# A change to a kernel

A Trainium2 kernel in Tile. Each change is traced through the code before it is run; then its result is given, and at the end why.

## The inputs

From the reference program:

~~~python
D_MODEL = 1024
BATCH = 1
SEQ = 1024
DEPTH = 1
DEC_BATCH = 8
DEC_SEQ = 16
PAST_LEN = 512
CHUNK = 64
N_HEADS = 8
HEAD_DIM = 64
ATTN_WIDTH = N_HEADS * HEAD_DIM
POOL_WINDOWS = (2, 4, 8, 16)
N_POOL_GROUPS = len(POOL_WINDOWS)
POOL_WIDTH = D_MODEL // 2
POOL_GROUP = POOL_WIDTH // N_POOL_GROUPS
POOL_STATE = max(POOL_WINDOWS) - 1
D_FF = 2816
CONV_WIDTH = 3
Q_BLOCK = 128
EPS = 1e-6
IN_WIDTH = 3 * ATTN_WIDTH + POOL_WIDTH + 2 * D_MODEL
kernel_name = "stick_breaking_pool_hybrid_stream_step"
_drawn_inputs = setup_inputs
def setup_inputs(seed: int = 0) -> dict:
    key = jax.random.key(seed)
    ks = jax.random.split(key, 24)
    f32 = jnp.float32
    nrm = lambda k, shape, scale: jax.random.normal(k, shape, f32) * scale
    return {
        "x_prompt": nrm(ks[0], (BATCH, SEQ, D_MODEL), 1.0),
        "x_sample": nrm(ks[1], (DEC_BATCH, DEC_SEQ, D_MODEL), 1.0),
        "cache_k": nrm(ks[2], (DEPTH, DEC_BATCH, PAST_LEN, N_HEADS, HEAD_DIM), 1.0),
        "cache_v": nrm(ks[3], (DEPTH, DEC_BATCH, PAST_LEN, N_HEADS, HEAD_DIM), 1.0),
        "state_pool": nrm(ks[4], (DEPTH, DEC_BATCH, POOL_STATE, POOL_WIDTH), 1.0),
        "state_conv": nrm(ks[5], (DEPTH, DEC_BATCH, CONV_WIDTH - 1, 2 * D_FF), 1.0),
        "norm_mix": 1.0 + nrm(ks[6], (DEPTH, D_MODEL), 0.02),
        "w_in": nrm(ks[7], (DEPTH, D_MODEL, IN_WIDTH), D_MODEL ** -0.5),
        "w_a": nrm(ks[8], (DEPTH, ATTN_WIDTH, D_MODEL), ATTN_WIDTH ** -0.5),
        "w_b": nrm(ks[9], (DEPTH, POOL_WIDTH, D_MODEL), POOL_WIDTH ** -0.5),
        "pool_w": nrm(ks[10], (DEPTH, N_POOL_GROUPS, POOL_GROUP, POOL_GROUP), POOL_GROUP ** -0.5),
        "pool_scale": 1.0 + nrm(ks[11], (DEPTH, POOL_WIDTH), 0.02),
        "w_o": nrm(ks[12], (DEPTH, D_MODEL, D_MODEL), D_MODEL ** -0.5),
        "norm_ffn": 1.0 + nrm(ks[13], (DEPTH, D_MODEL), 0.02),
        "w_up": nrm(ks[14], (DEPTH, D_MODEL, 2 * D_FF), D_MODEL ** -0.5),
        "conv_w": nrm(ks[15], (DEPTH, CONV_WIDTH, 2 * D_FF), CONV_WIDTH ** -0.5),
        "conv_b": nrm(ks[16], (DEPTH, 2 * D_FF), 0.01),
        "w_down": nrm(ks[17], (DEPTH, D_FF, D_MODEL), D_FF ** -0.5),
        "norm_final": 1.0 + nrm(ks[18], (D_MODEL,), 0.02),
    }
def setup_inputs(seed=0):
    import zlib
    import numpy as np
    out = dict(_drawn_inputs(seed))
    spreads = {}
    factors = {'norm_mix': 2.73,
     'pool_scale': 5.954,
     'norm_ffn': 7.404,
     'conv_b': 28.674,
     'norm_final': 24.298,
     'cache_k': 3.725}
    for name, (base, spread) in spreads.items():
        noise = np.random.default_rng([zlib.crc32(name.encode()), seed]).standard_normal(out[name].shape)
        drawn = base * np.exp(spread * noise) if base else spread * noise
        out[name] = __import__('jax').numpy.asarray(drawn.astype(out[name].dtype))
    for name, factor in factors.items():
        out[name] = (out[name] * factor).astype(out[name].dtype)
    return out
~~~

## The kernel

This version passes the check below. Parts that the changes do not touch are left out, as marked.

~~~python
from contextlib import ExitStack
import concourse.bass as bass
import concourse.tile as tile
from concourse import mybir
from concourse.masks import make_identity
from concourse._compat import with_exitstack
F32 = mybir.dt.float32
F32R = mybir.dt.float32r
BF16 = mybir.dt.bfloat16
AF = mybir.ActivationFunctionType
ALU = mybir.AluOpType
PSUM = bass.MemoryType.PSUM
DRAM = bass.MemoryType.DRAM
P = 128
D = 1024
SEQ = 1024
NB = 8
NS = 16
PAST = 512
HD = 64
AW = 512
DFF = 2816
NU = DFF // P
POOLW = (2, 4, 8, 16)
PST = 15
T = P + SEQ
NT = T // P
KD = D // P
CH = 384
NCH = T // CH
EPS = 1e-6
BIG = -(2.0 ** 100)
SCALE = HD ** -0.5
# ... lines 34 to 42 left out
):
# ... lines 44 to 49 left out
    def f32(ap):
        return ap.bitcast(F32)
    def mk_pool(name, side=None, space=None, stack=ctx):
        kw = dict(name=name, bufs=1)
        if space is not None:
            kw["space"] = space
        if side is not None:
            kw["side"] = side
        if space != DRAM:
            kw["reuse_waits"] = "tile"
        return stack.enter_context(tc.tile_pool(**kw))
    dram = mk_pool("dram", space=DRAM)
    cp = mk_pool("consts", "left")
    wp = mk_pool("weights", "left")
    sp_tb = [dram.tile([P, T], F32, name=f"sp_tb{c}") for c in range(KD)]
    sp_ga = [dram.tile([P, T], F32, name=f"sp_ga{c}") for c in range(KD)]
    sp_at = [dram.tile([P, SEQ], F32, name=f"sp_at{c}") for c in range(4)]
    ident = cp.tile([P, P], F32, name="ident")
# ... lines 68 to 97 stand in the diff
    w_in3 = w_in2.rearrange("(k p) c -> p k c", p=P)
    w_a3 = w_a[0].rearrange("(k p) c -> p k c", p=P)
# ... lines 100 to 107 stand in the diff
        pe.matmul(ps, lhsT=ll, rhs=rh, start=False, stop=stop)
    xp2 = x_prompt[0]
    xs3 = x_sample.rearrange("b t d -> t b d")
    def load_rows(dst, t, p2d, s3d):
        sync.dma_start(dst, s3d if t == 0 else p2d[(t - 1) * P:t * P, :])
    def store_rows(src, t, p2d, s3d):
        sync.dma_start(s3d if t == 0 else p2d[(t - 1) * P:t * P, :], src)
    def rms(pp, xt, gb, out, nm):
        ssq = pp.tile([P, 1], F32, tag="ssq", bufs=4, name=f"ssq_{nm}")
        act.activation(out, xt, AF.Square, accum_out=ssq)
        rs = pp.tile([P, 1], F32, tag="rs", bufs=4, name=f"rs_{nm}")
# ... lines 119 to 129 stand in the diff
        for k in range(nk):
            mm3(ps, hi[:, k, col:col + P], lo[:, k, col:col + P], th[:, k, o:o + n], tl[:, k, o:o + n],
                k == 0, k == nk - 1)
    def weave(main, fill):
        tm = sum(c for c, _ in main)
        tf = sum(c for c, _ in fill)
        am = af = 0.0
        i = 0
        for c, fn in main:
            fn()
            am += c
            while i < len(fill) and (af + 0.5 * fill[i][0]) * tm <= am * tf:
                fill[i][1]()
                af += fill[i][0]
                i += 1
        for _, fn in fill[i:]:
            fn()
    s_ps = ExitStack()
    psp = mk_pool("ps", space=PSUM, stack=s_ps)
    ZT = ("z", 3)
    TT = ("tp", 2)
    def pj(n, nm):
        return psp.tile([P, n], F32, tag="pj", bufs=2, name=nm)
    s_h = ExitStack()
    hp = mk_pool("hT", "right", stack=s_h)
    hTh = hp.tile([P, KD, T], F32R, name="hTh")
    hTl = hp.tile([P, KD, T], F32R, name="hTl")
    SB = PST * NB
    UZ = SB + P
    UP = UZ + PST
    UL = UP + SEQ
    CORD = (1, 2, 0)
    def chunk_parts(ps, c, dst, off_s, off_p):
        if c == 0:
            return [(dst[:, off_s:off_s + P], ps[:, 0:P]), (dst[:, off_p:off_p + CH - P], ps[:, P:CH])]
# ... lines 165 to 176 left out
    def norm_in(t):
# ... lines 178 to 181 left out
        xn = p1.tile([P, D], F32, tag="xn", bufs=3, name=f"xn{t}")
# ... lines 183 to 185 left out
        ps = pj(CH, f"u{g}_{c}")
        proj(ps, wt, 0, hTh, hTl, KD, c * CH)
        for d_, s_ in chunk_parts(ps, c, U[g], SB, UP):
# ... lines 189 to 192 left out
    for g in (3, 2):
        wu[g] = load_col(w_in3, 3 * AW + g * P, f"wu{g}")
# ... lines 195 to 198 left out
    wu[1] = load_col(w_in3, 3 * AW + P, "wu1")
    raw = p1.tile([P, KD, P], F32, name="wu0_r")
    wu[0] = (p1.tile([P, KD, P], F32R, name="wu0_h"), p1.tile([P, KD, P], F32R, name="wu0_l"))
    sync.dma_start(raw, w_in3[:, :, 3 * AW:3 * AW + P])
    act.copy(wu[0][0], raw)
# ... lines 204 to 209 stand in the diff
    for g in (3, 2, 1):
        u_unit(g, 2, wu[g])
    u_unit(0, 1, wu[0])
    u_unit(0, 2, wu[0])
    ps = psp.tile([P, 4], F32, tag="tp", bufs=2, name="tr_psrow")
    pe.transpose(ps, psrow, ident[:4, :4])
    dve.tensor_copy(pscale, ps)
    for g in (3, 2, 1, 0):
        pool.memset(U[g][:, UZ:UP], 0.0)
        ps = psp.tile([P, 120], F32, tag="tp", bufs=2, name=f"tr_sp{g}")
        pe.transpose(ps, spool[:, g * P:(g + 1) * P], ident[:120, :120])
# ... lines 221 to 257 left out
        ps = psp.tile([P, 2, P], F32, tag="av", bufs=1, name=f"tr_u{g}")
# ... lines 259 to 274 left out
        tbs[c8] = p1.tile([P, T], F32, tag="tb", bufs=3, name=f"tb{c8}")
# ... lines 276 to 280 left out
    def branch_b(c8):
        if c8 % 2 == 0:
            wbs[c8 // 2] = load_w(lambda r: [(r, w_b3[:, :, c8 * P:c8 * P + 2 * P])], [4, 2 * P], f"wb{c8}")
        tb = tbs[c8]
        for c in range(NCH):
            ps = psp.tile([P, CH], F32, tag="z", bufs=3, name=f"bb{c8}_{c}")
            proj(ps, wbs[c8 // 2], (c8 % 2) * P, pmh, pml, 4, c * CH)
            cs = slice(c * CH, (c + 1) * CH)
# ... lines 289 to 301 left out
    for c8 in range(KD):
        branch_b(c8)
        if c8 + 3 < KD:
            gate_b(c8 + 3)
    s1.close()
    s_u.close()
    s_samp = ExitStack()
    smp = mk_pool("samp", "left", stack=s_samp)
    qs_h = smp.tile([P, 4, P], F32R, name="qs_h")
    qs_l = smp.tile([P, 4, P], F32R, name="qs_l")
# ... lines 312 to 317 stand in the diff
    vview = (v_prompt[0, 0].rearrange("t h d -> t (h d)"), v_sample[0].rearrange("b t h d -> t b (h d)"))
    state = {}
    def qkv_units(p):
        units = []
# ... lines 322 to 346 stand in the diff
                for half in range(2):
                    ks = slice(half * 4, half * 4 + 4)
# ... lines 349 to 356 stand in the diff
                hi, lo = cell["kv"][k // 4]
# ... lines 358 to 364 stand in the diff
            store_rows(st[:, 0:P], t, kview[0][:, ps_], kview[1][:, :, ps_])
            store_rows(st[:, P:2 * P], t, vview[0][:, ps_], vview[1][:, :, ps_])
            if t == 0:
                pool.tensor_copy(vs[:, ps_], st[:, P:2 * P])
# ... lines 369 to 396 stand in the diff
            proj(ps, wt, 0, hTh, hTl, KD, c * CH)
            act.copy(ga[:, c * CH:(c + 1) * CH], ps)
        return [(3.9, lambda c=c: unit(c)) for c in range(NCH)]
    def gate_a_finish(cs):
        for c8 in cs:
# ... lines 402 to 410 stand in the diff
        act.activation(ev, ev, AF.Exp, scale=-1.0)
        act.activation(ev, ev, AF.Ln, bias=1.0)
        dve.scalar_tensor_tensor(ev, z, 0.0, ev, ALU.max, ALU.add)
        init = 0.0 if prev is None else prev[:, 0:1]
        dve.tensor_tensor_scan(Sv[:, ::-1], ev[:, ::-1], ev[:, ::-1], init, ALU.add, ALU.bypass)
        dve.tensor_tensor(ev, z, Sv, ALU.subtract)
        if outs is None:
            act.activation(ev, ev, AF.Exp)
        else:
            for dst, sl in outs:
                act.activation(ev[:, sl] if dst is None else dst, ev[:, sl], AF.Exp)
# ... lines 422 to 428 stand in the diff
        chunks = []
        def chunk(i, b0, nb, last):
            w = nb * P
            qc = slice(i * P, (i + 1) * P)
            kc = slice(b0 * P, b0 * P + w)
# ... lines 434 to 445 stand in the diff
            n = i + 1
            parts = [(0, n)] if n <= 4 else [(n - n // 2, n // 2), (0, n - n // 2)]
            for k, (b0, nb) in enumerate(parts):
                chunks.append((4 * (nb * P * 0.833 + 100) / 1000,
                               lambda i=i, b0=b0, nb=nb, k=k: chunk(i, b0, nb, k == 0)))
        nk = 2 * sb + 2
        cell = {}
        def tr(kb):
            diag = kb == nk - 2
            tp = psp.tile([P, 512], F32, tag="tp", bufs=2, name=f"tr_a{p}_{hh}_{sb}_{kb}")
# ... lines 456 to 463 left out
            ah = p2.tile([P, 512], F32R, tag="ah", bufs=2, name=f"ah{p}_{hh}_{sb}_{kb}")
            al = p2.tile([P, 512], F32R, tag="al", bufs=2, name=f"al{p}_{hh}_{sb}_{kb}")
            split(ah[:, :n], al[:, :n], tp[:, :n])
            cell[kb] = (ah, al, n, diag)
        def avm(kb):
            if "av" not in cell:
                cell["av"] = psp.tile([P, 2 * P], F32, tag="av", bufs=1, name=f"av{p}_{hh}_{sb}")
            av = cell["av"]
            ah, al, n, diag = cell.pop(kb)
            for j in range(2):
                v2 = vhl[:, kb + j, hh].rearrange("p a b -> p (a b)")
                dst = av[:, P:2 * P] if (diag and j == 1) else av
# ... lines 476 to 478 left out
            if kb == 0:
                if (p, sb) not in ats:
                    ats[p, sb] = p2.tile([P, 2 * P], F32, tag="at", bufs=2, name=f"at{p}_{sb}")
                at = ats[p, sb]
# ... lines 483 to 489 left out
        for k, kb in enumerate(kbs):
# ... lines 491 to 494 left out
            pieces.append((0.6, piece))
        pieces.append((0.4, lambda: avm(kbs[-1])))
        return chunks, pieces
    def zip_lists(a, b):
# ... lines 499 to 501 left out
        for i, x in enumerate(a):
            out.append(x)
            while j < nb_ and (j + 1) * na <= (i + 1) * nb_:
                out.append(b[j])
                j += 1
# ... lines 507 to 530 stand in the diff
    mh12 = m12p.tile([P, KD, C2], F32R, name="mh12")
    ml12 = m12p.tile([P, KD, C2], F32R, name="ml12")
    s_at = ExitStack()
# ... lines 534 to 649 stand in the diff
        if b > 0:
            main.append((1.0, lambda b=b: s_tr(b - 1)))
        if b + 1 < NB:
            for p in range(4):
# ... lines 654 to 671 stand in the diff
    al0 = p4.tile([P, 4, CH], F32R, name="al0")
    for p in range(4):
        atr = p4.tile([P, 2 * P], F32, tag="atr0", bufs=2, name=f"atr0_{p}")
# ... lines 675 to 696 stand in the diff
    sync.dma_start(gffn, norm_ffn[0:1, :].to_broadcast([P, D]))
    def conv_prep():
        vrow = p5.tile([44, 4, P], F32, name="vrow")
        for j in range(3):
            sync.dma_start(vrow[:, j, :], conv_w[0, j].rearrange("(m p) -> m p", p=P))
        sync.dma_start(vrow[:, 3, :], conv_b[0].rearrange("(m p) -> m p", p=P))
        ps = psp.tile([P, 4, 44], F32, tag="tp", bufs=2, name="tr_vrow")
        for j in range(4):
            pe.transpose(ps[:, j, :], vrow[:, j, :], ident[:44, :44])
# ... lines 706 to 745 stand in the diff
    EL = EP + SEQ
    gts = {}
    def up_unit(m):
        cc = []
        for s_ in range(2):
            u = s_ * NU + m
            wt = load_col(w_up3, u * P, f"wup{u}")
            E = p6.tile([P, EL], F32, tag="E", bufs=3, name=f"E{u}")
            C = p6.tile([P, T], F32, tag="C", bufs=3, name=f"C{u}")
            pool.memset(E[:, EZ:EP], 0.0)
# ... lines 756 to 762 stand in the diff
                    proj(ps, wt, 0, mh12, ml12, KD, (c - 1) * CH)
                for d_, s2_ in chunk_parts(ps, c, E, 16, EP):
                    act.copy(d_, s2_)
                act.activation(C[:, cs], ps, AF.Identity, scale=convp[:, 2, u:u + 1], bias=convp[:, 3, u:u + 1])
            for tap, sh in ((1, 1), (0, 2)):
                wv = convp[:, tap, u:u + 1]
                dve.scalar_tensor_tensor(C[:, 0:P], E[:, 16 - 8 * sh:EZ - 8 * sh], wv, C[:, 0:P], ALU.mult, ALU.add)
                dve.scalar_tensor_tensor(C[:, P:T], E[:, EP - sh:EL - sh], wv, C[:, P:T], ALU.mult, ALU.add)
            pool.tensor_copy(convo[:, u, 0:16], E[:, P:EZ])
            pool.tensor_copy(convo[:, u, 16:18], E[:, EL - 2:EL])
            cc.append(C)
        act.activation(cc[0], cc[0], AF.Gelu_apprx_tanh)
        dve.tensor_tensor(cc[0], cc[0], cc[1], ALU.mult)
        gh = p6.tile([P, T], F32R, tag="gh", bufs=3, name=f"gh{m}")
        gl = p6.tile([P, T], F32R, tag="gl", bufs=3, name=f"gl{m}")
        split(gh, gl, cc[0])
        gts[m] = (gh, gl)
    def final_norm(t):
        yo = p6.tile([P, D], F32, tag="C", bufs=3, name=f"yo{t}")
        rms(p6, x1[t], gfin, yo, f"y{t}")
        store_rows(yo, t, y_prompt[0], y_sample.rearrange("b t d -> t b d"))
    def down_group(ms, last=False):
# ... lines 785 to 804 stand in the diff
            act.copy(st[:, :n, :], ps[:, :n, :])
            c0 = (s_ * NU + m0) * P
            sync.dma_start(conv_sample[0, :, :, c0:c0 + n * P].rearrange("b j c -> j b c"), st[0:16, :n, :])
# ... lines 808 to 813 stand in the diff
            down_group([NU - 4, NU - 3])
    conv_rows(0)
    conv_rows(1)
    gfin = p6.tile([P, D], F32, tag="E", bufs=3, name="gfin")
    sync.dma_start(gfin, norm_final.rearrange("(o d) -> o d", o=1).to_broadcast([P, D]))
    down_group([NU - 2, NU - 1], last=True)
_INS = ['x_prompt', 'x_sample', 'cache_k', 'cache_v', 'state_pool', 'state_conv',
# ... lines 821 to 827 left out
def kernel(**inputs):
    import numpy as _np
    import concourse.bacc as _bacc
# ... lines 831 to 837 stand in the diff
        arrays[f"in_{name}_dram"] = a
        args.append(nc.dram_tensor(f"in_{name}_dram", a.shape, _mybir.dt.from_np(a.dtype), kind="ExternalInput").ap())
    for i, (shape, dtype) in enumerate(_OUTS):
        dt = _mybir.dt.from_np(_np.dtype(dtype))
        args.append(nc.dram_tensor(f"out_{i}_dram", shape, dt, kind="ExternalOutput").ap())
# ... lines 843 to 846 left out
~~~

## The check

Each version is built for the chip and then run in the instruction-level simulator with its race detector on. The run must end, and the outputs must be finite and agree with the reference within bounds. A version can fail by a data race, a semaphore race, a deadlock, NaN or inf, wrong values, a read of memory that it has not written, or a refusal by the build. The simulator fills memory that was never written with NaN and refuses most reads of bytes that still belong to an earlier tile. Tile gives a tile its slot at its first write; tiles of one tag take their slots in the order in which the code first writes them, while other ready work may be reordered; a deadlock over slots is found when the kernel is built.

## Change 1, to the kernel above

~~~diff
--- before.py
+++ after.py
@@ -68,30 +68,22 @@
     make_identity(nc, ident)
     ident16 = cp.tile([P, P], BF16, name="ident16")
     make_identity(nc, ident16)
-    mask = cp.tile([P, P], BF16, name="mask")
-    pool.memset(mask, 0.0)
-    pool.affine_select(out=mask, in_=mask, pattern=[[-1, P]], compare_op=ALU.is_gt,
-                       fill=BIG, base=0, channel_multiplier=1)
-    rep16 = cp.tile([16, P], BF16, name="rep16")
-    for h in range(8):
-        pool.tensor_copy(rep16[:, h * 16:(h + 1) * 16], ident16[:16, :16])
     neg_half = cp.tile([P, 1], F32, name="neg_half")
     pool.memset(neg_half, -0.5)
-    wcnt = cp.tile([P, 4, 16], F32, name="wcnt")
-    for g, w in enumerate(POOLW):
-        for j in range(w - 1):
-            pool.memset(wcnt[:, g, j:j + 1], 1.0 / (j + 1))
     pscale = cp.tile([P, 4], F32, name="pscale")
     def split(hi, lo, src):
         act.copy(hi, src)
         dve.tensor_tensor(lo, src, f32(hi), ALU.subtract)
-    def load_w(srcs, shape, name):
+    def load_w(srcs, shape, name, on_pool=False):
         raw = wp.tile([P] + shape, F32, tag="raw", bufs=2, name=f"{name}_r")
         hi = wp.tile([P] + shape, F32R, tag="hi", bufs=3, name=f"{name}_h")
         lo = wp.tile([P] + shape, F32R, tag="lo", bufs=3, name=f"{name}_l")
         for dst, src in srcs(raw):
             sync.dma_start(dst, src)
-        act.copy(hi, raw)
+        if on_pool:
+            pool.tensor_scalar(hi, raw, 1.0, None, ALU.mult)
+        else:
+            act.copy(hi, raw)
         pool.tensor_tensor(lo, raw, f32(hi), ALU.subtract)
         return hi, lo
     w_in2 = w_in[0]
@@ -100,8 +92,8 @@
     w_b3 = w_b[0].rearrange("(k p) c -> p k c", p=P)
     w_o3 = w_o[0].rearrange("(k p) c -> p k c", p=P)
     w_up3 = w_up[0].rearrange("(k p) c -> p k c", p=P)
-    def load_col(w3, c0, name):
-        return load_w(lambda r: [(r, w3[:, :, c0:c0 + P])], [KD, P], name)
+    def load_col(w3, c0, name, on_pool=False):
+        return load_w(lambda r: [(r, w3[:, :, c0:c0 + P])], [KD, P], name, on_pool)
     def mm3(ps, lh, ll, rh, rl, start, stop):
         pe.matmul(ps, lhsT=lh, rhs=rh, start=start, stop=False)
         pe.matmul(ps, lhsT=lh, rhs=rl, start=False, stop=False)
@@ -119,11 +111,13 @@
         pool.tensor_scalar(rs, ssq, 1.0 / D, EPS, ALU.mult, ALU.add)
         pool.tensor_tensor(rs, rs, neg_half, ALU.pow)
         dve.scalar_tensor_tensor(out, xt, rs, gb, ALU.mult, ALU.mult)
-    def to_T(tag, xn, th, tl, o, nm):
+    def to_T(tag, xn, th, tl, o, nm, pin=False):
         for j in range(2):
             ps = psp.tile([P, 4, P], F32, tag=tag[0], bufs=tag[1], name=f"tr_{nm}_{j}")
             for k in range(4):
-                pe.transpose(ps[:, k, :], xn[:, (4 * j + k) * P:(4 * j + k + 1) * P], ident)
+                ins = pe.transpose(ps[:, k, :], xn[:, (4 * j + k) * P:(4 * j + k + 1) * P], ident)
+                if pin and j == 0 and k == 0:
+                    tc.keep_in_program_order(ins)
             split(th[:, 4 * j:4 * j + 4, o:o + P], tl[:, 4 * j:4 * j + 4, o:o + P], ps)
     def proj(ps, wt, col, th, tl, nk, o, n=CH):
         hi, lo = wt
@@ -204,6 +198,17 @@
     pool.tensor_tensor(wu[0][1], raw, f32(wu[0][0]), ALU.subtract)
     for t in (1, 2, 0):
         norm_in(t)
+    mask = cp.tile([P, P], BF16, name="mask")
+    pool.memset(mask, 0.0)
+    pool.affine_select(out=mask, in_=mask, pattern=[[-1, P]], compare_op=ALU.is_gt,
+                       fill=BIG, base=0, channel_multiplier=1)
+    rep16 = cp.tile([16, P], BF16, name="rep16")
+    for h in range(8):
+        pool.tensor_copy(rep16[:, h * 16:(h + 1) * 16], ident16[:16, :16])
+    wcnt = cp.tile([P, 4, 16], F32, name="wcnt")
+    for g, w in enumerate(POOLW):
+        for j in range(w - 1):
+            pool.memset(wcnt[:, g, j:j + 1], 1.0 / (j + 1))
     sync.dma_start(spool, state_pool[0].rearrange("b j c -> j b c"))
     sync.dma_start(psrow, pool_scale[0].rearrange("(m p) -> m p", p=P))
     u_unit(1, 1, wu[1])
@@ -312,6 +317,7 @@
     ks_h = smp.tile([P, 4, P], F32R, name="ks_h")
     ks_l = smp.tile([P, 4, P], F32R, name="ks_l")
     vs = smp.tile([P, AW], F32, name="vs")
+    asmp = smp.tile([P, 4, P], F32, name="asmp")
     s2 = ExitStack()
     p2 = mk_pool("p2", "left", stack=s2)
     kview = (k_prompt[0, 0].rearrange("t h d -> t (h d)"), k_sample[0].rearrange("b t h d -> t b (h d)"))
@@ -322,25 +328,30 @@
         cell = {}
         def q_unit(c):
             if c == 0:
-                qh = p2.tile([P, SEQ], F32R, tag="qh", bufs=2, name=f"qh{p}")
+                qd = [p2.tile([P, SEQ], F32R, tag=f"qd{i}", bufs=2, name=f"qd{i}_{p}") for i in range(2)]
                 ql = p2.tile([P, SEQ], F32R, tag="ql", bufs=2, name=f"ql{p}")
-                kh = p2.tile([P, SEQ], F32R, tag="kh", bufs=2, name=f"kh{p}")
-                kl = p2.tile([P, SEQ], F32R, tag="kl", bufs=2, name=f"kl{p}")
+                kk = [p2.tile([P, SEQ], F32R, tag=f"kk{i}", bufs=2, name=f"kk{i}_{p}") for i in range(2)]
                 vhl = p2.tile([P, NT - 1, 2, 2, HD], F32R, tag="vhl", bufs=2, name=f"vhl{p}")
-                state[p] = (qh, ql, kh, kl, vhl)
-                cell["q"] = load_col(w_in3, p * P, f"wq{p}")
-            qh, ql = state[p][:2]
+                state[p] = (qd, ql, kk, vhl)
+                cell["q"] = load_col(w_in3, p * P, f"wq{p}", True)
+            qd, ql = state[p][:2]
             ps = pj(CH, f"q{p}_{c}")
             proj(ps, cell["q"], 0, hTh, hTl, KD, c * CH)
+            o0, n, src = 0, CH, ps
             if c == 0:
-                parts = [(ps[:, 0:P], qs_h[:, p, :], qs_l[:, p, :]),
-                         (ps[:, P:CH], qh[:, 0:CH - P], ql[:, 0:CH - P])]
+                act.activation(qs_h[:, p, :], ps[:, 0:P], AF.Copy, scale=SCALE)
+                dve.scalar_tensor_tensor(qs_l[:, p, :], ps[:, 0:P], SCALE, f32(qs_h[:, p, :]),
+                                         ALU.mult, ALU.subtract)
+                n, src = CH - P, ps[:, P:CH]
             else:
-                o = c * CH - P
-                parts = [(ps, qh[:, o:o + CH], ql[:, o:o + CH])]
-            for s_, h_, l_ in parts:
-                act.activation(h_, s_, AF.Copy, scale=SCALE)
-                dve.scalar_tensor_tensor(l_, s_, SCALE, f32(h_), ALU.mult, ALU.subtract)
+                o0 = c * CH - P
+            o = slice(o0, o0 + n)
+            for hh in range(2):
+                own = slice(hh * HD, (hh + 1) * HD)
+                oth = slice((1 - hh) * HD, (2 - hh) * HD)
+                act.activation(qd[hh][own, o], src[own], AF.Copy, scale=SCALE)
+                act.activation(qd[hh][oth, o], src[own], AF.Copy, scale=SCALE)
+                dve.scalar_tensor_tensor(ql[own, o], src[own], SCALE, f32(qd[hh][own, o]), ALU.mult, ALU.subtract)
         def kv_unit(t):
             if t == 0:
                 cell["kv"] = []
@@ -349,8 +360,8 @@
                     cell["kv"].append(load_w(
                         lambda r: [(r[:, :, 0, :], w_in3[:, ks, AW + p * P:AW + p * P + P]),
                                    (r[:, :, 1, :], w_in3[:, ks, 2 * AW + p * P:2 * AW + p * P + P])],
-                        [4, 2, P], f"wkv{p}_{half}"))
-            _, _, kh, kl, vhl = state[p]
+                        [4, 2, P], f"wkv{p}_{half}", True))
+            vhl = state[p][3]
             ps = pj(2 * P, f"kv{p}_{t}")
             tk = slice(t * P, (t + 1) * P)
             for k in range(KD):
@@ -358,7 +369,7 @@
                 mm3(ps, hTh[:, k, tk], hTl[:, k, tk],
                     hi[:, k % 4].rearrange("p a b -> p (a b)"), lo[:, k % 4].rearrange("p a b -> p (a b)"),
                     k == 0, k == KD - 1)
-            st = p2.tile([P, 2 * P], F32, tag="kvst", bufs=2, name=f"kvst{p}_{t}")
+            st = p2.tile([P, 2 * P], F32, tag="kvst", bufs=5, name=f"kvst{p}_{t}")
             act.copy(st, ps)
             cell[t] = st
             ps_ = slice(p * P, (p + 1) * P)
@@ -369,28 +380,34 @@
             else:
                 sv = st[:, P:2 * P].rearrange("p (h d) -> p h d", h=2)
                 split(vhl[:, t - 1, :, 0, :], vhl[:, t - 1, :, 1, :], sv)
-            if t > 0:
-                k_tr(t - 1)
-        def k_tr(t):
-            _, _, kh, kl, _ = state[p]
-            tp = psp.tile([P, P], F32, tag="tp", bufs=2, name=f"tr_k{p}_{t}")
-            pe.transpose(tp, cell.pop(t)[:, 0:P], ident)
-            if t == 0:
+        def k_tr(ts_):
+            kk = state[p][2]
+            n = len(ts_) * P
+            tp = psp.tile([P, n], F32, tag="tp", bufs=2, name=f"tr_k{p}_{ts_[0]}")
+            for i, t in enumerate(ts_):
+                pe.transpose(tp[:, i * P:(i + 1) * P], cell.pop(t)[:, 0:P], ident)
+            if ts_[0] == 0:
                 split(ks_h[:, p, :], ks_l[:, p, :], tp)
-            else:
-                o = slice((t - 1) * P, t * P)
-                split(kh[:, o], kl[:, o], tp)
+                return
+            o = slice((ts_[0] - 1) * P, (ts_[0] - 1) * P + n)
+            for hh in range(2):
+                own = slice(hh * HD, (hh + 1) * HD)
+                oth = slice((1 - hh) * HD, (2 - hh) * HD)
+                act.copy(kk[hh][own, o], tp[own])
+                dve.tensor_tensor(kk[hh][oth, o], tp[own], f32(kk[hh][own, o]), ALU.subtract)
         for c in range(NCH):
             units.append((3.9, lambda c=c: q_unit(c)))
         for t in range(NT):
             units.append((2.7, lambda t=t: kv_unit(t)))
-        units.append((0.3, lambda: k_tr(NT - 1)))
+            for ts_, after in (((0,), 1), ((1, 2, 3, 4), 5), ((5, 6, 7, 8), 8)):
+                if t == after:
+                    units.append((0.4, lambda ts_=ts_: k_tr(ts_)))
         return units
     gas = {}
     def gate_a_units(c8):
         def unit(c):
             if c == 0:
-                gas[c8] = (load_col(w_in3, 4 * AW + c8 * P, f"wga{c8}"),
+                gas[c8] = (load_col(w_in3, 4 * AW + c8 * P, f"wga{c8}", True),
                            p2.tile([P, T], F32, tag="ga", bufs=2, name=f"ga{c8}"))
             wt, ga = gas[c8]
             ps = pj(CH, f"ga{c8}_{c}")
@@ -402,9 +419,9 @@
             ga = gas.pop(c8)[1]
             tc.keep_in_program_order(act.activation(ga, ga, AF.Sigmoid))
             sync.dma_start(sp_ga[c8], ga)
-    def break_chain(pp, z, w, prev, tags, nm, outs=None):
-        e = pp.tile([P, tags[2]], F32, tag=tags[0], bufs=tags[3], name=f"e{nm}")
-        S = pp.tile([P, tags[2]], F32, tag=tags[1], bufs=tags[4], name=f"S{nm}")
+    def break_chain(pp, z, w, prev, nm, outs=None):
+        e = pp.tile([P, 512], F32, tag="e", bufs=7, name=f"e{nm}")
+        S = pp.tile([P, 512], F32, tag="S", bufs=3, name=f"S{nm}")
         ev = e[:, :w]
         Sv = S[:, :w]
         act.activation(ev, z, AF.Abs)
@@ -422,7 +439,7 @@
         return e, S
     ats = {}
     def attn_unit(p, sb, hh):
-        qh, ql, kh, kl, vhl = state[p]
+        qd, ql, kk, vhl = state[p]
         hs = slice(hh * HD, (hh + 1) * HD)
         blocks = {}
         prevS = {}
@@ -434,12 +451,11 @@
             nm = f"{p}_{hh}_{i}_{b0}"
             z = psp.tile([P, 512], F32, tag="z", bufs=3, name=f"z{nm}")
             zv = z[:, :w]
-            pe.matmul(zv, lhsT=qh[hs, qc], rhs=kh[hs, kc], start=True, stop=False)
-            pe.matmul(zv, lhsT=qh[hs, qc], rhs=kl[hs, kc], start=False, stop=False)
-            pe.matmul(zv, lhsT=ql[hs, qc], rhs=kh[hs, kc], start=False, stop=not last)
+            pe.matmul(zv, lhsT=qd[hh][:, qc], rhs=kk[hh][:, kc], start=True, stop=False)
+            pe.matmul(zv, lhsT=ql[hs, qc], rhs=kk[hh][hs, kc], start=False, stop=not last)
             if last:
                 pe.matmul(z[:, w - P:w], lhsT=ident16, rhs=mask, start=False, stop=True)
-            e, prevS[i] = break_chain(p2, zv, w, prevS.get(i), ("e", "S", 512, 7, 3), nm)
+            e, prevS[i] = break_chain(p2, zv, w, prevS.get(i), nm)
             for j in range(nb):
                 blocks[i, b0 + j] = e[:, j * P:(j + 1) * P]
         for i in (2 * sb, 2 * sb + 1):
@@ -507,24 +523,132 @@
         return out + b[j:]
     def exp_set():
         tc.keep_in_program_order(nc.scalar.preload_act_table_set("natural_log_exp_and_others"))
+    KA = PAST + NS
+    KL = PAST // 2
+    KR = KA - KL
+    bst = {}
+    qb = []
+    def s_setup():
+        for i in range(2):
+            q_ = p2.tile([P, 2, AW], F32R, tag="ql", bufs=2, name=f"qb{i}")
+            for j in range(2):
+                pool.memset(q_[:, j, :], 0.0)
+            qb.append(q_)
+    def s_load(b):
+        kr = p2.tile([P, 4, AW], F32, tag="vhl", bufs=2, name=f"kr{b}")
+        sync.dma_start(kr, cache_k[0, b].rearrange("(n p) h d -> p n (h d)", p=P))
+        vr = []
+        for i in range(2):
+            v_ = p2.tile([P, 2, AW], F32, tag=f"qd{i}", bufs=2, name=f"vr{b}_{i}")
+            sync.dma_start(v_, cache_v[0, b, 2 * i * P:2 * (i + 1) * P].rearrange("(n p) h d -> p n (h d)", p=P))
+            vr.append(v_)
+        bst[b] = dict(kr=kr, vr=vr)
+    def s_kt(b, p):
+        d_ = bst[b]
+        if p == 0:
+            for hl, src in (("h", ks_h), ("l", ks_l)):
+                d_[hl] = [p2.tile([P, 2, KA], F32R, tag=f"kk{i}", bufs=2, name=f"kt{hl}{b}_{i}") for i in range(2)]
+                for i in range(2):
+                    pool.tensor_copy(d_[hl][i][:, :, PAST:KA],
+                                     f32(src[:, 2 * i:2 * i + 2, :].rearrange("p a (t b) -> p a t b", b=NB)[:, :, :, b]))
+            for j, src in enumerate((qs_h, qs_l)):
+                for hh in range(2):
+                    hs = slice(hh * HD, (hh + 1) * HD)
+                    q_ = qb[b % 2]
+                    sv = f32(src[hs].rearrange("p a (t b) -> p a t b", b=NB)[:, :, :, b])
+                    pool.tensor_copy(q_[hs, j, 0:480].rearrange("p (a s) -> p a s", s=160)[:, :, hh * NS:(hh + 1) * NS],
+                                     sv[:, 0:3, :])
+                    pool.tensor_copy(q_[hs, j, 480 + hh * NS:480 + (hh + 1) * NS], sv[:, 3, :])
+        tp = psp.tile([P, PAST], F32, tag="tp", bufs=2, name=f"tr_kc{b}_{p}")
+        for n in range(4):
+            pe.transpose(tp[:, n * P:(n + 1) * P], d_["kr"][:, n, p * P:(p + 1) * P], ident)
+        split(d_["h"][p // 2][:, p % 2, :PAST], d_["l"][p // 2][:, p % 2, :PAST], tp)
+    def s_qk(b):
+        d_ = bst[b]
+        d_["tail"] = p2.tile([P, NS, NB], F32, tag="kvst", bufs=5, name=f"atail{b}")
+        pool.memset(d_["tail"], 0.0)
+        prev = None
+        for n in (1, 0):
+            w = KR if n else KL
+            z = psp.tile([P, KR], F32, tag="z", bufs=3, name=f"zs{b}_{n}")
+            kc = slice(KL, KA) if n else slice(0, KL)
+            for p in range(4):
+                pc = slice(p * P, (p + 1) * P)
+                mm3(z[:, :w], qb[b % 2][:, 0, pc], qb[b % 2][:, 1, pc],
+                    d_["h"][p // 2][:, p % 2, kc], d_["l"][p // 2][:, p % 2, kc], p == 0, n == 0 and p == 3)
+            outs = None
+            if n == 1:
+                pe.matmul(z[:, KL:KR], lhsT=rep16, rhs=mask[:16, :16], start=False, stop=True)
+                outs = [(None, slice(0, KL)), (d_["tail"][:, :, b], slice(KL, KR))]
+            d_[n], prev = break_chain(p2, z[:, :w], w, prev, f"s{b}_{n}", outs)
+    def s_tr(b):
+        d_ = bst[b]
+        a3 = p2.tile([P, 4, P], F32, tag="ah", bufs=2, name=f"a3_{b}")
+        a3t = p2.tile([P, P], F32, tag="kvst", bufs=5, name=f"a3t_{b}")
+        tp = psp.tile([P, 4, P], F32, tag="tp", bufs=2, name=f"tr_as{b}")
+        tq = psp.tile([P, P], F32, tag="tp", bufs=2, name=f"tr_at{b}")
+        for n in range(4):
+            pe.transpose(tp[:, n, :], d_[n // 2][:, (n % 2) * P:(n % 2 + 1) * P], ident)
+        pe.transpose(tq, d_["tail"].rearrange("p a b -> p (a b)"), ident)
+        act.copy(a3, tp)
+        act.copy(a3t, tq)
+        d_["a3"] = (a3, a3t)
+    def s_av(b):
+        d_ = bst.pop(b)
+        a3, a3t = d_["a3"]
+        av = psp.tile([P, 4, 32], F32, tag="av", bufs=1, name=f"avs{b}")
+        for p in range(4):
+            pc, rc = slice(p * P, (p + 1) * P), slice(p * 32, (p + 1) * 32)
+            for n in range(4):
+                pe.matmul(av[:, p, :], lhsT=d_["vr"][n // 2][:, n % 2, pc], rhs=a3[:, n, rc], start=(n == 0), stop=False)
+            pe.matmul(av[:, p, :], lhsT=vs[:, pc], rhs=a3t[:, rc], start=False, stop=True)
+        for hh in range(2):
+            hs = slice(hh * HD, (hh + 1) * HD)
+            dve.tensor_copy(asmp[hs].rearrange("p a (t b) -> p a t b", b=NB)[:, :, :, b],
+                            av[hs, :, hh * NS:(hh + 1) * NS])
+    was = {}
+    def merge_unit(pp, tg, c8, c, th, tl, o, mhc, mlc):
+        key = (c8 // 2, c == 0)
+        if key not in was:
+            q_ = c8 // 2
+            was[key] = load_w(lambda r: [(r, w_a3[:, :, q_ * 2 * P:(q_ + 1) * 2 * P])], [4, 2 * P],
+                              f"wa{q_}_{int(c == 0)}", True)
+        cs = slice(c * CH, (c + 1) * CH)
+        ga = pp.tile([P, CH], F32, tag=tg[0], bufs=2, name=f"gar{c8}_{c}")
+        tb = pp.tile([P, CH], F32, tag=tg[1], bufs=2, name=f"tbr{c8}_{c}")
+        sync.dma_start(ga, sp_ga[c8][:, cs])
+        sync.dma_start(tb, sp_tb[c8][:, cs])
+        ps = pj(CH, f"br_a{c8}_{c}")
+        proj(ps, was[key], (c8 % 2) * P, th, tl, 4, o)
+        dve.tensor_tensor(ga, ps, ga, ALU.mult)
+        pool.tensor_tensor(ga, ga, tb, ALU.add)
+        split(mhc[:, c8, o:o + CH], mlc[:, c8, o:o + CH], ga)
     for _, fn in qkv_units(0):
         fn()
     exp_set()
     late = []
+    GA = ((0,), (1,), (2, 3), (4, 5, 6, 7))
     for p in range(4):
         main = []
+        if p == 3:
+            main.append((0.1, lambda: s_load(0)))
         for sb in (3, 2, 1, 0):
             for hh in range(2):
                 chunks, pieces = attn_unit(p, sb, hh)
                 main += zip_lists(chunks, late)
                 late = pieces
-        fill = (qkv_units(p + 1) if p < 3 else []) + gate_a_units(2 * p) + gate_a_units(2 * p + 1)
+        fill = qkv_units(p + 1) if p < 3 else []
+        for i, c8 in enumerate(GA[p]):
+            fill += gate_a_units(c8)
+            if i == 1 and p == 3:
+                fill.append((0.1, lambda: gate_a_finish((4, 5))))
+                fill.append((0.1, exp_set))
+        if p == 3:
+            s_setup()
         weave(main, fill)
-        gate_a_finish((2 * p, 2 * p + 1))
-        exp_set()
-    for _, fn in late:
-        fn()
-    s2.close()
+        if p > 0:
+            gate_a_finish(((), (0, 1), (2, 3), (6, 7))[p])
+            exp_set()
     s_h.close()
     m12p = mk_pool("m12", "right")
     C2 = T - CH
@@ -534,116 +658,18 @@
     atp = mk_pool("at12", "right", stack=s_at)
     ah12 = atp.tile([P, 4, C2], F32R, name="ah12")
     al12 = atp.tile([P, 4, C2], F32R, name="al12")
-    asmp = smp.tile([P, 4, P], F32, name="asmp")
-    s3 = ExitStack()
-    p3 = mk_pool("p3", "left", stack=s3)
-    QS = 160
-    qb = []
-    for i in range(2):
-        hl = []
-        for nm in ("h", "l"):
-            q_ = p3.tile([P, 4 * QS], F32R, name=f"qb{nm}{i}")
-            zr = p3.tile([P, 4 * QS], F32, tag="zr", bufs=1, name=f"zr{nm}{i}")
-            pool.memset(zr, 0.0)
-            dve.tensor_copy(q_, zr)
-            hl.append(q_)
-        qb.append(hl)
-    atail = p3.tile([P, NB, NS, NB], F32, name="atail")
-    pool.memset(atail, 0.0)
-    for p in range(4):
-        for c in range(2):
-            atr = p3.tile([P, CH], F32, tag="atr", bufs=2, name=f"atr{p}_{c}")
-            o = slice(c * CH, (c + 1) * CH)
-            sync.dma_start(atr, sp_at[p][:, 2 * P + c * CH:2 * P + (c + 1) * CH])
+    def at_load(p):
+        for c in range(3):
+            atr = p2.tile([P, 2 * P], F32, tag="at", bufs=2, name=f"atr{p}_{c}")
+            o = slice(c * 2 * P, (c + 1) * 2 * P)
+            sync.dma_start(atr, sp_at[p][:, (c + 1) * 2 * P:(c + 2) * 2 * P])
             act.copy(ah12[:, p, o], atr)
             pool.tensor_tensor(al12[:, p, o], atr, f32(ah12[:, p, o]), ALU.subtract)
-    KA = PAST + NS
-    KL = PAST // 2
-    KR = KA - KL
-    bst = {}
-    def s_load(b):
-        kr = p3.tile([P, 4, AW], F32, tag="kr", bufs=2, name=f"kr{b}")
-        vr = p3.tile([P, 4, AW], F32, tag="vr", bufs=2, name=f"vr{b}")
-        sync.dma_start(kr, cache_k[0, b].rearrange("(n p) h d -> p n (h d)", p=P))
-        sync.dma_start(vr, cache_v[0, b].rearrange("(n p) h d -> p n (h d)", p=P))
-        bst[b] = dict(kr=kr, vr=vr)
-    def s_kt(b, p):
-        if p == 0:
-            s_load(b)
-        d_ = bst[b]
-        if p == 0:
-            d_["kth"] = p3.tile([P, 4, KA], F32R, tag="kth", bufs=1, name=f"kth{b}")
-            d_["ktl"] = p3.tile([P, 4, KA], F32R, tag="ktl", bufs=1, name=f"ktl{b}")
-            for dst, src in ((d_["kth"], ks_h), (d_["ktl"], ks_l)):
-                pool.tensor_copy(dst[:, :, PAST:KA], f32(src.rearrange("p a (t b) -> p a t b", b=NB)[:, :, :, b]))
-            for q_, src in zip(qb[b % 2], (qs_h, qs_l)):
-                for hh in range(2):
-                    hs = slice(hh * HD, (hh + 1) * HD)
-                    pool.tensor_copy(q_[hs].rearrange("p (a s) -> p a s", s=QS)[:, :, hh * NS:(hh + 1) * NS],
-                                     f32(src[hs].rearrange("p a (t b) -> p a t b", b=NB)[:, :, :, b]))
-        tp = psp.tile([P, PAST], F32, tag="tp", bufs=2, name=f"tr_kc{b}_{p}")
-        for n in range(4):
-            pe.transpose(tp[:, n * P:(n + 1) * P], d_["kr"][:, n, p * P:(p + 1) * P], ident)
-        split(d_["kth"][:, p, :PAST], d_["ktl"][:, p, :PAST], tp)
-    def s_qk(b):
-        d_ = bst[b]
-        prev = None
-        for n in (1, 0):
-            w = KR if n else KL
-            z = psp.tile([P, KR], F32, tag="z", bufs=3, name=f"zs{b}_{n}")
-            kc = slice(KL, KA) if n else slice(0, KL)
-            for p in range(4):
-                pc = slice(p * P, (p + 1) * P)
-                mm3(z[:, :w], qb[b % 2][0][:, pc], qb[b % 2][1][:, pc], d_["kth"][:, p, kc], d_["ktl"][:, p, kc],
-                    p == 0, n == 0 and p == 3)
-            outs = None
-            if n == 1:
-                pe.matmul(z[:, KL:KR], lhsT=rep16, rhs=mask[:16, :16], start=False, stop=True)
-                outs = [(None, slice(0, KL)), (atail[:, b, :, b], slice(KL, KR))]
-            d_[n], prev = break_chain(p3, z[:, :w], w, prev, ("e3", "S3", KR, 4, 2), f"s{b}_{n}", outs)
-    def s_tr(b):
-        d_ = bst[b]
-        a3 = p3.tile([P, 5, P], F32, tag="a3", bufs=2, name=f"a3_{b}")
-        tp = psp.tile([P, 4, P], F32, tag="tp", bufs=2, name=f"tr_as{b}")
-        tq = psp.tile([P, P], F32, tag="tp", bufs=2, name=f"tr_at{b}")
-        for n in range(4):
-            pe.transpose(tp[:, n, :], d_[n // 2][:, (n % 2) * P:(n % 2 + 1) * P], ident)
-        pe.transpose(tq, atail[:, b].rearrange("p a b -> p (a b)"), ident)
-        act.copy(a3[:, 0:4, :], tp)
-        act.copy(a3[:, 4, :], tq)
-        d_["a3"] = a3
-    def s_av(b):
-        d_ = bst.pop(b)
-        a3 = d_["a3"]
-        av = psp.tile([P, 4, 32], F32, tag="av", bufs=1, name=f"avs{b}")
-        for p in range(4):
-            for n in range(5):
-                lv = d_["vr"][:, n, p * P:(p + 1) * P] if n < 4 else vs[:, p * P:(p + 1) * P]
-                pe.matmul(av[:, p, :], lhsT=lv, rhs=a3[:, n, p * 32:(p + 1) * 32], start=(n == 0), stop=(n == 4))
-        for hh in range(2):
-            hs = slice(hh * HD, (hh + 1) * HD)
-            dve.tensor_copy(asmp[hs].rearrange("p a (t b) -> p a t b", b=NB)[:, :, :, b],
-                            av[hs, :, hh * NS:(hh + 1) * NS])
-    was = {}
-    def merge_unit(pp, c8, c, th, tl, o, mhc, mlc):
-        key = (c8 // 2, c == 0)
-        if key not in was:
-            q_ = c8 // 2
-            was[key] = load_w(lambda r: [(r, w_a3[:, :, q_ * 2 * P:(q_ + 1) * 2 * P])], [4, 2 * P],
-                              f"wa{q_}_{int(c == 0)}")
-        cs = slice(c * CH, (c + 1) * CH)
-        ga = pp.tile([P, CH], F32, tag="gar", bufs=2, name=f"gar{c8}_{c}")
-        tb = pp.tile([P, CH], F32, tag="tbr", bufs=2, name=f"tbr{c8}_{c}")
-        sync.dma_start(ga, sp_ga[c8][:, cs])
-        sync.dma_start(tb, sp_tb[c8][:, cs])
-        ps = pj(CH, f"br_a{c8}_{c}")
-        proj(ps, was[key], (c8 % 2) * P, th, tl, 4, o)
-        dve.tensor_tensor(ga, ps, ga, ALU.mult)
-        pool.tensor_tensor(ga, ga, tb, ALU.add)
-        split(mhc[:, c8, o:o + CH], mlc[:, c8, o:o + CH], ga)
+    main = []
     for p in range(4):
-        s_kt(0, p)
-    main = []
+        main.append((0.5, lambda p=p: s_kt(0, p)))
+    main += late
+    main.append((0.1, lambda: s_load(1)))
     for b in range(NB + 1):
         if b < NB:
             main.append((2.7, lambda b=b: s_qk(b)))
@@ -654,18 +680,52 @@
                 main.append((0.5, lambda b=b, p=p: s_kt(b + 1, p)))
         if b > 0:
             main.append((4.3, lambda b=b: s_av(b - 1)))
+        if b + 2 < NB:
+            main.append((0.1, lambda b=b: s_load(b + 2)))
     fill = []
+    for p in range(4):
+        fill.append((1.5, lambda p=p: at_load(p)))
     for c8 in range(KD):
         for c in (1, 2):
-            fill.append((1.9, lambda c8=c8, c=c: merge_unit(p3, c8, c, ah12, al12, (c - 1) * CH, mh12, ml12)))
+            fill.append((1.9, lambda c8=c8, c=c: merge_unit(p2, ("al", "ga"), c8, c, ah12, al12, (c - 1) * CH,
+                                                            mh12, ml12)))
     weave(main, fill)
-    s3.close()
+    s2.close()
     s_at.close()
     m0p = mk_pool("m0", "right")
     mh0 = m0p.tile([P, KD, CH], F32R, name="mh0")
     ml0 = m0p.tile([P, KD, CH], F32R, name="ml0")
     xpool = mk_pool("x1", "right")
     x1 = [xpool.tile([P, D], F32, name=f"x1_{t}") for t in range(NT)]
+    s_wo = ExitStack()
+    wop = mk_pool("wo", "right", stack=s_wo)
+    TORD = (3, 4, 5, 6, 7, 8, 0, 1, 2)
+    def load_wo(hf):
+        wo = []
+        for i in range(4):
+            raw = wp.tile([P, 2, 512], F32, tag="raw", bufs=2, name=f"wo{hf}_{i}_r")
+            hi = wop.tile([P, 2, 512], F32R, tag="woh", bufs=5, name=f"wo{hf}_{i}_h")
+            lo = wop.tile([P, 2, 512], F32R, tag="wol", bufs=5, name=f"wo{hf}_{i}_l")
+            sync.dma_start(raw, w_o3[:, 2 * i:2 * i + 2, hf * 512:(hf + 1) * 512])
+            act.copy(hi, raw)
+            pool.tensor_tensor(lo, raw, f32(hi), ALU.subtract)
+            wo.append((hi, lo))
+        return wo
+    def mcol(t):
+        if t < 3:
+            return mh0, ml0, t * P
+        return mh12, ml12, (t - 3) * P
+    def out_mm(wo, hf, t):
+        th, tl, o = mcol(t)
+        ps = psp.tile([P, 512], F32, tag="z", bufs=3, name=f"o{hf}_{t}")
+        for k in range(KD):
+            hi, lo = wo[k // 2]
+            mm3(ps, th[:, k, o:o + P], tl[:, k, o:o + P], hi[:, k % 2, :], lo[:, k % 2, :], k == 0, k == KD - 1)
+        xs = x1[t][:, hf * 512:(hf + 1) * 512]
+        dve.tensor_tensor(xs, ps, xs, ALU.add)
+    wo = load_wo(0)
+    for t in TORD:
+        load_rows(x1[t], t, xp2, xs3)
     s4 = ExitStack()
     p4 = mk_pool("p4", "left", stack=s4)
     ah0 = p4.tile([P, 4, CH], F32R, name="ah0")
@@ -675,22 +735,17 @@
         sync.dma_start(atr, sp_at[p][:, 0:2 * P])
         act.copy(ah0[:, p, P:CH], atr)
         pool.tensor_tensor(al0[:, p, P:CH], atr, f32(ah0[:, p, P:CH]), ALU.subtract)
+    out_mm(wo, 0, 3)
+    out_mm(wo, 0, 4)
     split(ah0[:, :, 0:P], al0[:, :, 0:P], asmp)
-    for c8 in range(KD):
-        merge_unit(p4, c8, 0, ah0, al0, 0, mh0, ml0)
+    main = [(1.9, lambda c8=c8: merge_unit(p4, ("gar", "tbr"), c8, 0, ah0, al0, 0, mh0, ml0)) for c8 in range(KD)]
+    weave(main, [(5.1, lambda t=t: out_mm(wo, 0, t)) for t in (5, 6, 7, 8)])
     s4.close()
     s_samp.close()
     fcp = mk_pool("fconst", "left")
     sconvT = fcp.tile([P, 2 * NU, 16], F32, name="sconvT")
     convp = fcp.tile([P, 4, 2 * NU], F32, name="convp")
     convo = fcp.tile([P, 2 * NU, 18], F32, name="convo")
-    def mcol(t):
-        if t < 3:
-            return mh0, ml0, t * P
-        return mh12, ml12, (t - 3) * P
-    TORD = (3, 4, 5, 6, 7, 8, 0, 1, 2)
-    for t in TORD:
-        load_rows(x1[t], t, xp2, xs3)
     s5 = ExitStack()
     p5 = mk_pool("p5", "left", stack=s5)
     gffn = p5.tile([P, D], F32, name="gffn")
@@ -706,40 +761,30 @@
         act.copy(convp, ps)
         for i in range(6):
             n0, n1 = i * 8, min(i * 8 + 8, 2 * NU)
-            sr = p5.tile([16, 8, P], F32, tag="scr", bufs=1, name=f"scr{i}")
+            sr = p5.tile([16, 8, P], F32, tag="scr", bufs=2, name=f"scr{i}")
             sync.dma_start(sr[:, :n1 - n0, :], state_conv[0, :, :, n0 * P:n1 * P].rearrange("b j c -> j b c"))
             ps = psp.tile([P, 8, 16], F32, tag="tp", bufs=2, name=f"tr_sc{i}")
             for m in range(n0, n1):
                 pe.transpose(ps[:, m - n0, :], sr[:, m - n0, :], ident[:16, :16])
             act.copy(sconvT[:, n0:n1, :], ps[:, :n1 - n0, :])
-    for hf in range(2):
-        wo = []
-        for i in range(4):
-            raw = wp.tile([P, 2, 512], F32, tag="raw", bufs=2, name=f"wo{hf}_{i}_r")
-            hi = p5.tile([P, 2, 512], F32R, tag="woh", bufs=5, name=f"wo{hf}_{i}_h")
-            lo = p5.tile([P, 2, 512], F32R, tag="wol", bufs=5, name=f"wo{hf}_{i}_l")
-            sync.dma_start(raw, w_o3[:, 2 * i:2 * i + 2, hf * 512:(hf + 1) * 512])
-            act.copy(hi, raw)
-            pool.tensor_tensor(lo, raw, f32(hi), ALU.subtract)
-            wo.append((hi, lo))
-        for t in TORD:
-            th, tl, o = mcol(t)
-            ps = pj(512, f"o{hf}_{t}")
-            for k in range(KD):
-                hi, lo = wo[k // 2]
-                mm3(ps, th[:, k, o:o + P], tl[:, k, o:o + P], hi[:, k % 2, :], lo[:, k % 2, :],
-                    k == 0, k == KD - 1)
-            xs = x1[t][:, hf * 512:(hf + 1) * 512]
-            dve.tensor_tensor(xs, ps, xs, ALU.add)
-            if hf == 1:
-                xn = p5.tile([P, D], F32, tag="xn5", bufs=2, name=f"xnf{t}")
-                rms(p5, x1[t], gffn, xn, f"f{t}")
-                to_T(ZT, xn, th, tl, o, f"f{t}")
-        if hf == 0:
-            conv_prep()
-    s5.close()
-    s_ps.close()
-    psf = mk_pool("psf", space=PSUM)
+    xns = {}
+    def norm2(t):
+        xn = p5.tile([P, D], F32, tag="xn5", bufs=3, name=f"xnf{t}")
+        rms(p5, x1[t], gffn, xn, f"f{t}")
+        xns[t] = xn
+    def norm2_T(t):
+        th, tl, o = mcol(t)
+        to_T(("pj", 2), xns.pop(t), th, tl, o, f"f{t}", True)
+    for t in (0, 1, 2):
+        out_mm(wo, 0, t)
+    wo = load_wo(1)
+    conv_prep()
+    for i, t in enumerate(TORD):
+        out_mm(wo, 1, t)
+        norm2(t)
+        if i >= 2:
+            norm2_T(TORD[i - 2])
+    s_wo.close()
     p6 = mk_pool("p6", "left")
     EZ = 16 + P
     EP = EZ + 2
@@ -756,7 +801,7 @@
             pool.tensor_copy(E[:, 0:16], sconvT[:, u, :])
             for c in CORD:
                 cs = slice(c * CH, (c + 1) * CH)
-                ps = psf.tile([P, CH], F32, tag="up", bufs=4, name=f"up{u}_{c}")
+                ps = psp.tile([P, CH], F32, tag="z", bufs=3, name=f"up{u}_{c}")
                 if c == 0:
                     proj(ps, wt, 0, mh0, ml0, KD, 0)
                 else:
@@ -785,20 +830,20 @@
         ws = [load_w(lambda r: [(r, w_down[0, m * P:(m + 1) * P, :])], [D], f"wd{m}") for m in ms]
         for t in range(NT):
             tk = slice(t * P, (t + 1) * P)
-            ps = psf.tile([P, D], F32, tag="dn", bufs=2, name=f"dn{ms[0]}_{t}")
             for hf in range(2):
+                ps = psp.tile([P, 512], F32, tag="tp" if hf else "pj", bufs=2, name=f"dn{ms[0]}_{t}_{hf}")
                 hs = slice(hf * 512, (hf + 1) * 512)
                 for i, m in enumerate(ms):
                     gh, gl = gts[m]
                     wh, wl = ws[i]
-                    mm3(ps[:, hs], gh[:, tk], gl[:, tk], wh[:, hs], wl[:, hs], i == 0, i == len(ms) - 1)
-            dve.tensor_tensor(x1[t], ps, x1[t], ALU.add)
+                    mm3(ps, gh[:, tk], gl[:, tk], wh[:, hs], wl[:, hs], i == 0, i == len(ms) - 1)
+                dve.tensor_tensor(x1[t][:, hs], ps, x1[t][:, hs], ALU.add)
             if last:
                 final_norm(t)
     def conv_rows(s_):
         for m0 in range(0, NU, 4):
             n = min(4, NU - m0)
-            ps = psf.tile([18, 4, P], F32, tag="up", bufs=4, name=f"tr_co{s_}_{m0}")
+            ps = psp.tile([18, 4, P], F32, tag="av", bufs=1, name=f"tr_co{s_}_{m0}")
             for j in range(n):
                 pe.transpose(ps[:, j, :], convo[:, s_ * NU + m0 + j, :], ident)
             st = p6.tile([18, 4, P], F32, tag="cst", bufs=2, name=f"cst{s_}_{m0}")
@@ -808,6 +853,9 @@
             sync.dma_start(conv_prompt[0, 0, :, c0:c0 + n * P], st[16:18, :n, :])
     for m in range(NU):
         up_unit(m)
+        if m == 0:
+            for t in TORD[-2:]:
+                norm2_T(t)
         if m >= 2 and m % 2 == 0 and m < NU - 2:
             down_group([m - 2, m - 1])
         if m == NU - 1:
@@ -831,7 +879,7 @@
     import concourse.tile as _tile
     from concourse import mybir as _mybir
     from concourse.bass_utils import run_bass_kernel_spmd as _run
-    nc = _bacc.Bacc("TRN2", target_bir_lowering=False, num_devices=1)
+    nc = _bacc.Bacc("TRN2", target_bir_lowering=False, num_devices=1, dynamic_dma_scratch_size=1024)
     arrays, args = {}, []
     for name in _INS:
         a = _np.ascontiguousarray(inputs[name])
~~~

### Trace

1. The hunks in order.
 - `mask`, `rep16`, `wcnt` move after `norm_in`; `load_w` gains `on_pool`; `to_T` gains `pin`.
 - `asmp` is allocated earlier in `samp`; `qh/kh/kl` become `qd0/qd1`, `kk0/kk1`; `kvst` goes from 2 to 5 slots; `k_tr` works on groups of blocks.
 - `break_chain` takes fixed tags; the score product becomes two matmuls.
 - The sample phase moves from `p3` into tags of `p2` (`ql`, `vhl`, `qd*`, `kk*`, `kvst`, `e`, `S`, `ah`, `al`, `ga`, `at`); gates are redistributed.
 - New pool `wo` on the right; `out_mm` moves earlier and uses `z`.
 - `p5`: `scr` 1 to 2 slots, `xn5` 2 to 3; `s5.close()`, `s_ps.close()` and `psf` go; `norm2_T` of two blocks moves behind `up_unit(0)`.
 - `up`, `dn`, `tr_co` use PSUM tags of `psp`; the DMA scratch becomes 1024 bytes.

2. Moved constants. `mask` and `rep16` are first read in attention and sample work, after the new place. `wcnt` belongs to the pooling code, partly left out; the printed `u_unit` calls follow the definition. The move closes.

3. Does the new score product give the same sum? `qd[hh]` holds the high part of q in both halves. `kk[hh]` holds k high in `own` and, by `dve.tensor_tensor(kk[hh][oth, o], tp[own], f32(kk[hh][own, o]), ALU.subtract)`, k low in `oth`. The 128-row matmul gives qh·kh + qh·kl; the second, with `ql[hs]` and `kk[hh][hs]`, gives ql·kh. Those are the three old terms. Columns: c=0 writes 0:256, c=1 256:640, c=2 640:1024. Group (1,2,3,4) writes 0:512 and (5,6,7,8) 512:1024. Every byte read is written. The DVE inputs are one PSUM and one SBUF operand, both on partitions `own`, so no SBUF pair crosses quadrants.

4. Can `kvst` run out? After t=1, block 0 is popped. Blocks 1 to 5 occupy five slots, then `k_tr((1,2,3,4))` frees four before t=6. Blocks 5 to 8 need four. In the sample phase `tail` and `a3t` share the tag, with at most about four alive. Enough slots.

5. First writes placed before the last read of the old holder. `s_setup` writes `qb1` in the slot of `ql3`, whose readers come in the p=3 weave. The memset is Pool work, and nothing in attention p=3 needs `qb1`, so other ready work goes ahead. `kr0` takes the slot of `vhl2`, read by the late pieces of p=2, which do not need `kr0`. `vr{b+2}` waits for `s_av(b)`, which does not need it. `at_load(0)` comes after the fourth `s_kt`, before the late pieces; `atr0_1` needs the slot of `ats[3,0]` or of `atr0_0`, and the first write of `ats[3,0]` lies in p=3 already. No cycle appears.

6. Sample layout. `qb` has nonzero columns at 0, 160, 320 and 480, so rows 0, 32, 64 and 96 of successive 128-column groups, as with the old stride of 160. `pool.memset` now writes an F32R tile directly, where the old code went through an F32 tile and `dve.tensor_copy`. The Trainium skill does not say whether that dtype is accepted; it remains a minor doubt.

7. PSUM. Tags `z` 3, `tp` 2, `pj` 2, `av` 1 make 8 banks. `[P, 512]`, `[P, CH]` and `[18, 4, P]` in F32 each fit 2 KiB. With `psf` gone, the total stays at 8 banks.

8. SBUF per partition in the `p2` phase. Consts: 512+256+256+256+4+256+16 = 1556. Weights: 8 × 4096 = 32768. `samp`: 12288. `p2`: `qd` 16384, `ql` 8192, `kk` 4 × 4224 = 16896, `vhl` 16384, `kvst` 5120, `ga` 9216, `e` 14336, `S` 6144, `ah`/`al` 8192, `at` 2048, `avt` 1024, sum 103936. `hT`: 73728. Total 224276. By the Trainium skill's SBUF page a partition has 224 KiB = 229376 bytes before the descriptor scratch; less 1024 that is 228352. This phase fits, by about 4,000 bytes before padding, and explains the smaller scratch.

9. SBUF with `wo` and `p5`. Right: `m12` 49152, `m0` 24576, `x1` 36864, `wo` 40960 = 151552. Left with `p4`: 1556+32768+12288+20480 = 67092, total 218644. Left with `p5` instead: 34324 + `fconst` 6688 + `p5` 26624 = 67636, total 219188. Both fit.

10. What stands when `p6` opens? Only `s_wo.close()` comes before `p6 = mk_pool("p6", "left")`. The diff deletes `s5.close()` and adds none; `norm2_T(t)` at `m == 0` still reads `xns` tiles of `p5`. So does `p6` fit above a live `p5`?
 - `p5`: `gffn` 4096, `vrow` 2048, `scr` 2 × 4096, `xn5` 3 × 4096 = 26624, plus small `ssq`/`rs`.
 - `p6`: EL = 16+128+2+1024 = 1170, so `E` 3 × 4680 = 14040; `C` 3 × 4608 = 13824; `gh` and `gl` 6 × 4608 = 27648; `cst` 2 × 2048 = 4096. Sum 59608.
 - Left: 1556+32768+6688+26624+59608 = 127244.
 - Right: 49152+24576+36864 = 110592.
 - Total: 237836.

11. Cross-check: without `p5` the sum is 211212, under the about 208 KiB that 224 KiB less 16 KiB leaves, consistent with the earlier kernel passing. With `p5` it exceeds 228352 by 9484 bytes, and even the physical 229376. The lines between `s_wo.close()` and `p6` are printed in full, and no close of `s5` appears among them. The `reuse_waits` option does not shrink a pool that is still open, as far as the printed lines show.

12. Weighing. The arithmetic, slot order and PSUM budget hold where traced. The F32R memset is a possible objection, also at build time. The space shortfall in the last phase holds on every schedule and precedes any simulation. The forecast is that the build refuses the kernel for lack of SBUF when `p6` is placed beside the open `p5`.

Verdict before the run: the build refuses it (chance of passing: 14 in 100).

### Result

The version was refused by the build.

~~~text
AssertionError: memset: ap has dtype dt.float32r, which MEMSET cannot write (the compiler back end fails NEFF generation with NCC_IXCG864, an ISA check); memset a float32 bitcast of the access pattern instead, ap.bitcast(dt.float32), which fills it with the constant's float32 bits (a float32r matmul truncates the low 12 mantissa bits of whatever the tile holds)
  line 892, in kernel: trunk_kernel(tc, *args)
  line 647, in trunk_kernel: s_setup()
  line 535, in s_setup: pool.memset(q_[:, j, :], 0.0)
~~~

## Trying a fix

The message says that `memset` cannot write `dt.float32r`. In `s_setup` (called at line 647), line 535 passes `q_[:, j, :]`, and the change declares `q_` as F32R; the old code cleared an F32 tile. Bitcasting the output supplies the zeros, as `f32` already does elsewhere.

Two faults lie behind it. Step 10 holds: open `p5` beside `p6` needs 237836 of 228352 bytes. Only `xn5` must outlive `p5`, so it needs its own pool below, and `s5` must close. Further, `norm2_T` for blocks 1 and 2 is emitted after `up_unit(0)`, whose `c == 0` product already reads their `mh0` columns. It must precede that product; placing it there keeps it behind chunks 1 and 2. The stack `s_ps` also lost its close.

~~~diff
--- before.py
+++ after.py
@@ -533,5 +533,5 @@
             q_ = p2.tile([P, 2, AW], F32R, tag="ql", bufs=2, name=f"qb{i}")
             for j in range(2):
-                pool.memset(q_[:, j, :], 0.0)
+                pool.memset(f32(q_[:, j, :]), 0.0)
             qb.append(q_)
     def s_load(b):
@@ -744,4 +744,5 @@
     s_samp.close()
     fcp = mk_pool("fconst", "left")
+    xnp = mk_pool("xn5", "left")
     sconvT = fcp.tile([P, 2 * NU, 16], F32, name="sconvT")
     convp = fcp.tile([P, 4, 2 * NU], F32, name="convp")
@@ -770,5 +771,5 @@
     xns = {}
     def norm2(t):
-        xn = p5.tile([P, D], F32, tag="xn5", bufs=3, name=f"xnf{t}")
+        xn = xnp.tile([P, D], F32, tag="xn5", bufs=3, name=f"xnf{t}")
         rms(p5, x1[t], gffn, xn, f"f{t}")
         xns[t] = xn
@@ -785,4 +786,5 @@
         if i >= 2:
             norm2_T(TORD[i - 2])
+    s5.close()
     s_wo.close()
     p6 = mk_pool("p6", "left")
@@ -804,4 +806,7 @@
                 ps = psp.tile([P, CH], F32, tag="z", bufs=3, name=f"up{u}_{c}")
                 if c == 0:
+                    if u == 0:
+                        for t in TORD[-2:]:
+                            norm2_T(t)
                     proj(ps, wt, 0, mh0, ml0, KD, 0)
                 else:
@@ -854,7 +859,4 @@
     for m in range(NU):
         up_unit(m)
-        if m == 0:
-            for t in TORD[-2:]:
-                norm2_T(t)
         if m >= 2 and m % 2 == 0 and m < NU - 2:
             down_group([m - 2, m - 1])
@@ -866,4 +868,5 @@
     sync.dma_start(gfin, norm_final.rearrange("(o d) -> o d", o=1).to_broadcast([P, D]))
     down_group([NU - 2, NU - 1], last=True)
+    s_ps.close()
 _INS = ['x_prompt', 'x_sample', 'cache_k', 'cache_v', 'state_pool', 'state_conv',
         'norm_mix', 'w_in', 'w_a', 'w_b', 'pool_w', 'pool_scale', 'w_o', 'norm_ffn',
~~~

The bitcast gives the memset a dtype that the message itself names. The last phase now needs 211212 + 12288 = 223500 bytes, under 228352 with 4852 left for padding, and three `xn5` slots cover the two blocks still pending. Block transposes use `pj`, apart from the `z` accumulators. The main risks are the tight `p2` phase, early slot claims such as `qb1`, and a check on float32r operands filled by a bitcast memset. Passing is more likely than not. Chance of passing: 69 in 100.

The patched version passed the check.

The run confirms the patched version as a whole, in the simulator and not on a chip. The patch cures the build fault and keeps the new layout. No run tested the pool move, the `norm2_T` move or `s_ps.close()` alone. The case for the first two rests on the byte sums and on the order of the printed code. It gives up little: the last two `norm2_T` calls no longer follow all of `up_unit(0)`, and `xn5` holds 12288 bytes to the end.

## Why change 1 failed

The rule comes from the message: MEMSET cannot write an F32R operand. Before the change, `pool.memset(zr, 0.0)` on an F32 tile and then `dve.tensor_copy(q_, zr)` kept these lines within it. A float32r matmul truncates the low 12 mantissa bits, and those of zero are already clear, so the bitcast fill keeps the value.

On a chip. The build refuses this version, so no program exists and nothing reaches a chip.

On a chip. The build refuses this version, so no program exists and nothing reaches a chip.

The trace in hindsight. The refusal was forecast, but from a wrong leading cause. Step 12 decided it with "refuses the kernel for lack of SBUF when `p6` is placed", while the build stopped earlier, in `s_setup()`. Step 6 found the true line but left it "a minor doubt", and step 12 called it "a possible objection".

The sums of steps 9 to 11 recount correctly, with an excess of 9484 bytes in the last phase. No run tested that shortfall. The patched version does not have it.

The trace also missed a fault of values. Step 10 notes `norm2_T(t)` at `m == 0`, but not that `up_unit(0)` has by then read all of `mh0` and `ml0`. Columns 128 to 383 there still hold the merged values that were the input of `out_mm`, not the normalised ones. No run showed this fault alone, since the refused build never ran it; the patched version removes it in the code.

Step 5 rests on how the scheduler orders ready work. The refusal itself settles only the memset doubt.

To carry over. For every memset, check the dtype of the access pattern that it writes: the build refuses F32R, whether or not a staging tile stood there before, and a bitcast to F32 is accepted. Rank a build objection by where its line stands in the trace of the kernel.
